# A change to a kernel

A Trainium2 kernel in raw Bass. Each change is traced through the code before it is run; then its result is given, and at the end why.

## The inputs

From the reference program:

~~~python
D_MODEL = 1024
BATCH = 1
SEQ = 512
DEPTH = 2
HEAD_DIM = 64
SSD_WIDTH = D_MODEL // 2
SSD_HEADS = SSD_WIDTH // HEAD_DIM
SSD_GROUPS = 2
SSD_STATE = 128
SSD_CONV = 4
SSD_CHUNK = 128
SSD_CONV_DIM = SSD_WIDTH + 2 * SSD_GROUPS * SSD_STATE
SB_WIDTH = D_MODEL // 4
SB_HEADS = SB_WIDTH // HEAD_DIM
SB_BLOCK = 128
NSA_WIDTH = D_MODEL // 4
NSA_HEADS = NSA_WIDTH // HEAD_DIM
CMP_LEN = 32
CMP_STRIDE = 16
SEL_BLOCK = 64
SEL_TOPK = 16
WINDOW = 512
NSA_QBLOCK = 128
FORCE_SCORE = 1e9
MIX_WIDTH = SSD_WIDTH + SB_WIDTH + NSA_WIDTH
ROT_DIM = HEAD_DIM // 4
ROPE_THETA = 500000.0
PEER_HEADS = 8
N_KEYS = 128
N_EXPERTS = N_KEYS * N_KEYS
PEER_TOPK = 16
PEER_QDIM = 256
PEER_TOKEN_BLOCK = 128
NORM_EPS = 1e-6
IN_SIZES = (SSD_WIDTH, SSD_CONV_DIM, SSD_HEADS, 3 * SB_WIDTH, NSA_WIDTH, 6 * HEAD_DIM, 3 * NSA_HEADS)
IN_DIM = sum(IN_SIZES)
IN_SPLITS = tuple(sum(IN_SIZES[:i + 1]) for i in range(len(IN_SIZES) - 1))
kernel_name = "hybrid_ssd_stickbreak_nsa_peer"
def setup_inputs(seed: int = 0) -> dict:
    key = jax.random.key(seed)
    ks = jax.random.split(key, 24)
    L, D = DEPTH, D_MODEL
    nrm = lambda k, shape, scale: jax.random.normal(k, shape, jnp.float32) * scale
    dt0 = jnp.exp(jax.random.uniform(ks[5], (L, SSD_HEADS), jnp.float32, math.log(1e-3), math.log(1e-1)))
    return {
        "x": nrm(ks[0], (BATCH, SEQ, D), 1.0),
        "norm1_w": 1.0 + nrm(ks[1], (L, D), 0.02),
        "w_in": nrm(ks[2], (L, D, IN_DIM), D ** -0.5),
        "conv_w": nrm(ks[3], (L, SSD_CONV, SSD_CONV_DIM), SSD_CONV ** -0.5),
        "conv_b": nrm(ks[4], (L, SSD_CONV_DIM), 0.02),
        "dt_bias": dt0 + jnp.log(-jnp.expm1(-dt0)),
        "a_log": jnp.log(jax.random.uniform(ks[6], (L, SSD_HEADS), jnp.float32, 1.0, 16.0)),
        "d_skip": 1.0 + nrm(ks[7], (L, SSD_HEADS), 0.02),
        "ssd_norm_w": 1.0 + nrm(ks[8], (L, SSD_WIDTH), 0.02),
        "sb_out_w": 1.0 + nrm(ks[9], (L, SB_WIDTH), 0.02),
        "nsa_q_norm_w": 1.0 + nrm(ks[10], (L, HEAD_DIM), 0.02),
        "nsa_k_norm_w": 1.0 + nrm(ks[11], (L, 3, HEAD_DIM), 0.02),
        "nsa_cmp_pos": nrm(ks[12], (L, 2, CMP_LEN, HEAD_DIM), 0.1),
        "nsa_cmp_w": nrm(ks[13], (L, 2, CMP_LEN * HEAD_DIM, HEAD_DIM), (CMP_LEN * HEAD_DIM) ** -0.5),
        "nsa_out_w": 1.0 + nrm(ks[14], (L, NSA_WIDTH), 0.02),
        "w_out": nrm(ks[15], (L, MIX_WIDTH, D), MIX_WIDTH ** -0.5),
        "norm2_w": 1.0 + nrm(ks[16], (L, D), 0.02),
        "peer_w_q": nrm(ks[17], (L, D, PEER_HEADS * PEER_QDIM), D ** -0.5),
        "peer_sub_keys": nrm(ks[18], (L, 2, N_KEYS, PEER_QDIM // 2), (PEER_QDIM // 2) ** -0.5),
        "peer_u": nrm(ks[19], (L, N_EXPERTS, D), D ** -0.5),
        "peer_v": nrm(ks[20], (L, N_EXPERTS, D), (PEER_HEADS * PEER_TOPK) ** -0.5),
    }
def setup_inputs(seed=0):
    import zlib
    import numpy as np
    out = dict(_drawn_inputs(seed))
    spreads = {}
    factors = {'conv_b': 2.833,
     'd_skip': 6.479,
     'ssd_norm_w': 3.981,
     'sb_out_w': 5.266,
     'nsa_q_norm_w': 5.759,
     'nsa_k_norm_w': 6.968,
     'nsa_out_w': 5.031,
     'norm2_w': 8.0}
    for name, (base, spread) in spreads.items():
        noise = np.random.default_rng([zlib.crc32(name.encode()), seed]).standard_normal(out[name].shape)
        drawn = base * np.exp(spread * noise) if base else spread * noise
        out[name] = __import__('jax').numpy.asarray(drawn.astype(out[name].dtype))
    for name, factor in factors.items():
        out[name] = (out[name] * factor).astype(out[name].dtype)
    return out
~~~

## The kernel

This version passes the check below. Parts that the changes do not touch are left out, as marked.

~~~python
from contextlib import ExitStack
import numpy as np
import concourse.bass as bass
from concourse import mybir
DEPTH, SEQ, D, P = 2, 512, 1024, 128
BLOCKS = SEQ // P
KT = D // P
HD = 64
SSD_W, SSD_H, SSD_N, TAPS = 512, 8, 128, 4
SB_H, NSA_H = 4, 4
CMP_LEN, CMP_STRIDE, CMP_PAD = 32, 16, 32
PEER_H, TOPK, KEYS = 8, 16, 128
EXPERTS = KEYS * KEYS
SLOTS = PEER_H * TOPK
# ... lines 15 to 20 left out
S_XS, S_B, S_C, S_Z, S_SBQ, S_SBK, S_VB, S_NA, S_CMP, S_OUT, S_Q = 0, 2, 3, 4, 6, 7, 8, 10, 12, 13, 17
W_SLOTS = 25
W_RING = 3
GROUPS = [(0, 0, 2), (0, 2, 2), (1, 0, 2), (1, 2, 2)]
# ... lines 25 to 63 stand in the diff
    return out
ROW_OF = placement()
CONST, PARAM = {}, {}
def packed(pieces, table):
    at, parts = 0, []
    for name, piece in pieces.items():
        piece = np.asarray(piece, np.float32)
        table[name] = (at, at + piece.shape[-1])
# ... lines 72 to 74 left out
def constants():
    i = np.arange(P)
    row, col = i[:, None], i[None, :]
    last = np.arange(CMP_PAD) * CMP_STRIDE + CMP_LEN - 1
# ... lines 79 to 186 left out
ORDER = [{name: i for i, (name, *_) in enumerate(p)} for p in PHASES]
assert all(len(o) == len(p) for o, p in zip(ORDER, PHASES))
def slots(n):
    work = np.array([max(cost) + .5 for _, *cost in PHASES[n]])
    lo, route, hi = beside(n)
    at, out = ORDER[n]["r0"], []
    for part, lo, hi in ((work[:at], lo, route), (work[at:], route, hi)):
# ... lines 194 to 201 stand in the diff
        for i in range(GROUPS_OF_FOUR + 2):
            at = lo + 1 + (hi - lo - 1) * i / (GROUPS_OF_FOUR + 2)
            if i < GROUPS_OF_FOUR:
                out += [(f"h{b}.{i}", at), (f"s{b}.{i}", at)]
            if 0 <= i - 1 < GROUPS_OF_FOUR:
                out.append((f"w{b}.{i - 1}", at))
# ... lines 208 to 216 stand in the diff
def trunk(nc, x_dram, const_dram, param_dram, w_dram, u_dram, v_dram, out_dram):
    fp32, u32 = mybir.dt.float32, mybir.dt.uint32
    ALU, ACT, AX = mybir.AluOpType, mybir.ActivationFunctionType, mybir.AxisListType
    V, S, T, G = nc.vector, nc.scalar, nc.tensor, nc.gpsimd
    ctx = ExitStack()
    with ctx:
        def sb(name, shape, dt=fp32):
            return ctx.enter_context(nc.sbuf_tensor(name, shape, dt))
        fixed_consts = CONST["tri"][0]
# ... lines 226 to 228 left out
        def const(name):
            lo, hi = CONST[name]
            return consts[:, lo:hi] if hi <= fixed_consts else part("consts", hi - lo, lo - fixed_consts)
        def param(name):
            lo, hi = PARAM[name]
            return params[:, lo:hi]
        h2, rows = sb("h2", [P, D]), sb("rows", [P, ROWS, D])
        dots, gel, wgt = (sb(n, [P, 2, SLOTS]) for n in ("dots", "gel", "wgt"))
        idx = sb("idx", [P, 2, 2 * SLOTS], u32)
# ... lines 238 to 245 left out
        at = [0]
# ... lines 247 to 257 left out
        def part(name, n, skip=0):
            lo = lo_of[name] + skip
# ... lines 260 to 262 left out
        ident, iota, iota16 = const("ident"), const("iota"), const("iota")[:, 0:TOPK]
# ... lines 264 to 267 left out
        early_X = pairs(part("X", 2 * D))
# ... lines 269 to 275 left out
        first_keyT, weightT = sb("first_keyT", [P, P]), arena[:, 2 * KEYS * P:2 * KEYS * P + P]
# ... lines 277 to 305 left out
        at_r = [0]
# ... lines 307 to 319 left out
        BANKS = 6
        banks = [ctx.enter_context(nc.psum_tensor(f"bank{i}", [P, 512], fp32)) for i in range(BANKS)]
        sems = {}
        def sig(name):
            if name not in sems:
                sems[name] = ctx.enter_context(nc.semaphore(name))
            return sems[name]
        placed, taken, free_in = {}, [0] * BANKS, [-1000] * (BANKS - 1)
        def take(pe, name, done, n=None):
# ... lines 329 to 336 stand in the diff
                pe.wait_ge(sig(f"bank{n}_free"), taken[n])
            taken[n] += 1
            placed[name] = (n, taken[n])
            return banks[n]
        def full(ins, name):
            return ins.then_inc(sig(f"bank{placed[name][0]}_full"), 1)
        def wait_full(eng, name):
            n, count = placed[name]
            eng.wait_ge(sig(f"bank{n}_full"), count)
            return banks[n]
        def freed(ins, name):
            return ins.then_inc(sig(f"bank{placed[name][0]}_free"), 1)
        def wait_freed(eng, name):
            n, count = placed[name]
            eng.wait_ge(sig(f"bank{n}_free"), count)
# ... lines 352 to 357 left out
        class InOrder:
            def __init__(self, eng, name):
                self.eng, self.sem, self.n = eng, sig(name), 0
# ... lines 361 to 364 left out
            def upto(self, n):
                self.eng.wait_ge(self.sem, n)
            def __call__(self, ins):
                self.upto(self.put(ins))
        class Phases:
            def __init__(self, names, slot_of, tracks):
                self.names, self.slot_of = names, slot_of
                self.tracks = [[t, next(t, None)] for t in tracks]
                self.done = 0
            def run(self, count):
                while self.done < count:
                    for track in self.tracks:
                        while track[1] == self.names[self.done]:
                            track[1] = next(track[0], None)
                    self.done += 1
                if count == len(self.names):
                    assert all(at is None for _, at in self.tracks), self.tracks
            def after(self, slot):
                self.run(int((self.slot_of <= slot).sum()))
            def all(self):
# ... lines 385 to 396 stand in the diff
        quarter = [slice(b * 256, (b + 1) * 256) for b in range(4)]
        def wide(n, kb):
            _, f, nb = GROUPS[n]
            return min(nb, f + nb - kb) * P
        def col_of(n, kb):
            return kb // 2 * 512 + kb % 2 * GROUPS[n][2] * P
        def banked(n):
            _, f, nb = GROUPS[n]
            return [[(kb, col_of(n, kb) - col_of(n, lo), wide(n, kb)) for kb in range(lo, min(lo + 2, f + nb))] for lo in range(0, f + nb, 2)]
# ... lines 406 to 415 stand in the diff
            return rows[:, row]
        def wait_rows_used(eng, s):
            if KIND[s] == "u":
                eng.wait_ge(sig("u_used"), NTH_OF_KIND[s] + 1)
            elif BY_VECTOR[NTH_OF_KIND[s]]:
# ... lines 421 to 430 stand in the diff
            l, f, nb = GROUPS[n]
            W = nb * P
# ... lines 433 to 454 left out
            def tokens(name, b, i, done, width=256):
# ... lines 456 to 458 left out
                for k in range(KT):
                    last = T.matmul(out[:, 0:width], HT[:, k, blk[b]], cols(i)[:, k, 0:width], start=(k == 0), stop=(k == KT - 1))
                full(last, f"{n}.{name}")
            def head():
                for b in range(nb):
# ... lines 464 to 471 stand in the diff
                    if j == 0:
                        for b in range(nb):
                            for half in range(2):
                                wait_freed(pe, f"{n}.h{b}{half}")
# ... lines 476 to 483 left out
            def ssd():
# ... lines 485 to 501 left out
                for b in range(nb):
                    for g_ in range(2):
# ... lines 504 to 507 left out
                        for h in range(4):
                            at_h = 8 * b + 4 * g_ + h
# ... lines 510 to 518 left out
                    if f or b:
                        out = take(pe, f"{n}.yo{b}", f"ya{b}")
                        wait_freed(pe, f"{n}.st{b - 1}" if b else f"{n - 1}.st{GROUPS[n - 1][2] - 1}")
# ... lines 522 to 651 left out
            def attention():
                for k in range(8 * nb + 5):
# ... lines 654 to 671 left out
                    if 0 <= k - 5 < 8 * nb:
# ... lines 673 to 677 left out
                        lo = HD * (i // NSA_H)
# ... lines 679 to 682 left out
            def out_():
# ... lines 684 to 696 left out
                for k in range(2 * PEER_H + 2):
                    yield f"r{k}"
                    if k == 0:
                        for b in range(nb):
                            for half in range(2):
                                wait_freed(pe, f"{n}.n{b}{half}")
                    if k < 2 * PEER_H:
                        features("q", k, S_Q + k // 2, f"r{k + 1}")
                    if k >= 2:
                        m = k - 2
                        out = take(pe, f"{n}.sc{m}", f"r{m + 3}")
                        wait_freed(pe, f"{n}.q{m}")
                        for b in range(nb):
                            last = T.matmul(out[:, blk[b]], qT[m % 2][:, blk[b]], param("keys")[:, m % 2 * P:(m % 2 + 1) * P],
# ... lines 711 to 745 stand in the diff
                        for half in range(2):
# ... lines 747 to 763 stand in the diff
                    i = before(t)[0]
                    if at_t == by_tensor[0]:
                        pe.wait_ge(sig("x_done"), b)
                    pe.wait_ge(sig("diag"), i + 1)
                    row = wait_row(pe, s)
                    for half in range(2):
                        at_h = slice(half * 512, (half + 1) * 512)
# ... lines 771 to 780 stand in the diff
            here = slice(f * P, f * P + W)
            def copy(dst, src, **k):
                return S.activation(dst, src, ACT.Copy, **k)
            def squares(dst, src, name, b):
                return S.activation(dst, src, ACT.Square, accum_out=sm["ss" + name][:, b:b + 1])
            def rstd(name, width, hi, lo=0):
                out = sm["rs" + name][:, lo:hi]
                chain(S.activation(out, sm["ss" + name][:, lo:hi], ACT.Ln, scale=1.0 / width, bias=const("eps")))
                return S.activation(out, out, ACT.Exp, scale=-0.5)
            def diagonal(name, b, at_d):
                made(copy(dg[:, at_d + b], ident, scale=sm["rs" + name][:, b:b + 1]), "diag" + name)
            def head():
# ... lines 793 to 800 stand in the diff
                    if l == 0:
                        act.wait_ge(sig(f"x_in{f // 2}"), 16)
# ... lines 803 to 910 left out
            def stick_w():
                for h in range(SB_H):
                    yield f"sw{h}"
                    bank = wait_full(act, f"{n}.so{h}")
                    at_h = SSD_W + h * HD
# ... lines 916 to 938 left out
            def keys():
                for b in range(nb):
                    yield f"ne{b}"
# ... lines 942 to 949 stand in the diff
                yield "ke"
                bank = wait_full(act, f"{n}.kt")
                freed(copy(kbd, bank[:, 0:64]), f"{n}.kt")
# ... lines 953 to 958 left out
            def attention():
                for k in range(2, 8 * nb + 5):
                    yield f"t{k}"
                    if k - 2 < 8 * nb:
# ... lines 963 to 969 left out
                        freed(S.activation(probs[j % 2][:, 0:width], wait_full(act, f"{n}.s{j}")[:, 0:width], ACT.Exp,
# ... lines 971 to 986 left out
            def out_():
# ... lines 988 to 998 left out
                for k in range(1, 2 * PEER_H + 3):
# ... lines 1000 to 1006 left out
                    if k >= 3:
# ... lines 1008 to 1011 left out
                        freed(copy(sc_s[m % 2][:, 0:nb].rearrange("p b k -> p (b k)"), bank[:, 0:W]), f"{n}.sc{m}")
                yield "g1"
# ... lines 1014 to 1035 stand in the diff
                            ins = S.activation(hot[:, t], iota, ACT.Abs, scale=-1.0, bias=first_keyT[:, at_t:at_t + 1])
                        chain(ins)
                        made(S.activation(hot, hot, ACT.Relu, scale=-1.0, bias=1.0), "hot1")
# ... lines 1039 to 1082 stand in the diff
            def tt(out, in0, in1, op=ALU.mult):
                return V.tensor_tensor(out, in0, in1, op)
            def evacuate(name, b, weight):
                for half in range(2):
                    bank = wait_full(dve, f"{n}.{name}{b}{half}")
                    freed(tt(HT[:, 4 * half:4 * half + 4, blk[b]], bank[:].rearrange("p (k t) -> p k t", k=4),
                             over(param(weight)[:, 4 * half:4 * half + 4], P)), f"{n}.{name}{b}{half}")
            def head():
                for b in range(nb):
# ... lines 1092 to 1099 stand in the diff
                    yield f"cv{i}"
                    tap = lambda t: param("conv_w")[:, i * TAPS + t:i * TAPS + t + 1]
                    wait_freed(dve, f"{n}.f{i}")
# ... lines 1103 to 1105 left out
                    for t in range(1, TAPS):
                        ins = V.scalar_tensor_tensor(xbc[:, i, 0:W], xin[:, i, t:t + W], tap(t), xbc[:, i, 0:W], ALU.mult, ALU.add)
# ... lines 1108 to 1113 left out
            def ssd():
# ... lines 1115 to 1147 left out
                for b in range(nb):
# ... lines 1149 to 1158 left out
                    if f or b:
                        bank = wait_full(dve, f"{n}.yo{b}")
                        dve.wait_ge(sig("ed"), nth(n, "ed", 1))
                        chain(tt(y, y, wait_full(dve, f"{n}.yd{b}")[:], ALU.add))
# ... lines 1163 to 1165 left out
                    else:
                        freed(tt(y, wait_full(dve, f"{n}.yd{b}")[:], y, ALU.add), f"{n}.yd{b}")
# ... lines 1168 to 1359 left out
            def route():
                for k in range(4, 23):
                    yield f"r{k}"
                    rows = []
                    m, c, d = k - 4, cand_at(k), cand_at(k - 1)
                    if m < 2 * PEER_H:
                        h, half = divmod(m, 2)
# ... lines 1367 to 1380 left out
                    if m < 2 * PEER_H:
                        h, half = divmod(m, 2)
# ... lines 1383 to 1394 left out
                first, second = picked[:, 0, 0:nb], picked[:, 1, 0:nb]
                chain(V.scalar_tensor_tensor(second, first, float(KEYS), second, ALU.mult, ALU.add))
                made(V.tensor_scalar(idx[:, n % 2, 0:nb * SLOTS], second.rearrange("p b s -> p (b s)"), float(l * EXPERTS), None, ALU.add), "idx")
                yield "g2"
                dve.wait_ge(sig("g_exp"), nth(n, "g_exp", 1))
                some = slice(0, PEER_H * nb)
                by_h = lambda name: sm[name][:, some].rearrange("p (b h) -> p b h", b=nb)
                chain(V.tensor_reduce(by_h("gsum"), g3, AX.X, ALU.add))
                chain(V.reciprocal(sm["grec"][:, some], sm["gsum"][:, some]))
# ... lines 1404 to 1449 stand in the diff
                    if at_s == 0:
                        dve.wait_ge(sig("rs5"), nth(m, "rs5", 1))
                        dve.wait_ge(sig("gate"), nth(m, "gate", 1))
                        dve.wait_ge(sig("n2w_in"), 16 * (GROUPS[m][0] + 1))
# ... lines 1454 to 1457 left out
                    row = wait_row(dve, s)
                    if at_s == 0 and b >= 2:
# ... lines 1460 to 1471 stand in the diff
                if KIND[s] == "v":
                    t, b, at_t = v_slot(s)
                    Xb = x_of(b)
                    if BY_VECTOR[t]:
                        row = wait_row(dve, s)
                        dve.wait_ge(sig("weights"), (b * SLOTS + at_t) // TOPK + 1)
                        if before(t)[1]:
                            dve.wait_ge(sig("v_used_vector"), before(t)[1])
                        made(V.scalar_tensor_tensor(Xb, row, wgt[:, b % 2, at_t:at_t + 1], Xb, ALU.mult, ALU.add), "v_used_vector")
                    if at_t == SLOTS - 1:
# ... lines 1482 to 1491 stand in the diff
            heads = lambda t: t.rearrange("p (h d) -> p h d", d=HD)
            def all_():
# ... lines 1494 to 1502 stand in the diff
                else:
                    made(G.memset(xin[:, :, 0:TAPS - 1], 0.0), "carry")
                if f + nb < BLOCKS:
                    yield "xt0"
                    wait_freed(pool, f"{n}.f7")
                    G.tensor_copy(tail, xin[:, :, W:W + TAPS - 1]).then_inc(sig("tail"), 1)
                    pool.wait_ge(sig("tail"), tails(n))
# ... lines 1510 to 1545 stand in the diff
                        for row in range(at_r, at_r + 2):
# ... lines 1547 to 1562 stand in the diff
            for n, (l, f, nb) in enumerate(GROUPS):
                for i in range(W_SLOTS):
                    at_n = n * W_SLOTS + i
                    if n and i == 0 and l > GROUPS[n - 1][0]:
                        sy.wait_ge(sig("gate"), nth(n, "gate", 0))
                        sy.dma_start(params[:], param_dram[l, :, 0:few]).then_inc(sig("params_in"), 16)
# ... lines 1569 to 1575 stand in the diff
                        sy.dma_start(params[:], param_dram[0, :, 0:few]).then_inc(sig("params_in"), 16)
                    if at_n >= W_RING:
                        m, j = divmod(at_n - W_RING, W_SLOTS)
                        wait_full(sy, f"{m}.{slot_end(GROUPS[m][2])[j]}")
                    sy.dma_start(w_ring[:, at_n % W_RING], w_dram[l, i]).then_inc(sig(f"w_in{at_n % W_RING}"), 16)
# ... lines 1581 to 1588 stand in the diff
            for b in range(BLOCKS):
                sy.wait_ge(sig(f"out{b}"), 16)
        with nc.Block() as block:
            @block.tensor
            def _(pe):
                tensor_program(pe)
            @block.scalar
            def _(act):
                scalar_program(act)
            @block.vector
            def _(dve):
                vector_program(dve)
            @block.gpsimd
            def _(pool):
                pool_program(pool)
            @block.sync
            def _(sy):
# ... lines 1606 to 1620 left out
~~~

## The check

Each version is built for the chip and then run in the instruction-level simulator with its race detector on. The run must end, and the outputs must be finite and agree with the reference within bounds. A version can fail by a data race, a semaphore race, a deadlock, NaN or inf, wrong values, a read of memory that it has not written, or a refusal by the build. The simulator fills memory that was never written with NaN and refuses most reads of bytes that still belong to an earlier tile.

## Change 1, to the kernel above

~~~diff
--- before.py
+++ after.py
@@ -25,39 +25,53 @@
 STEPS = len(GROUPS)
 MOST = 2 * P
 STAGE = 2 * SLOTS
-STAGES = [("u", 0, 1), ("u", 1, None), ("v", 1, 2), ("u", 2, 3), ("u", 3, None), ("v", 3, None)]
-GATHERS = STAGE * len(STAGES)
-DENSE = 2
+DENSE_STEP = 2
+LAG = TOPK + 4
 FOUR, GROUPS_OF_FOUR = 4, P // 4
 ROWS, DIAG_RING = 12, 5
 BESIDE_HOTS, BESIDE_STREAM, STREAM = 10, 6, 3
 EARLY = 40
-DIAG_LEAD, POOL_LAG = 2, 8
+DIAG_LEAD, POOL_LAG = 2, 4
 ALONE = 18
+def gathers():
+    out = []
+    for t in range(DENSE_STEP * STAGE + LAG):
+        out.append(("u", *divmod(t, STAGE), t))
+        if t >= LAG:
+            out.append(("v", *divmod(t - LAG, STAGE), t))
+    out += [("u", *divmod(t, STAGE), t) for t in range(DENSE_STEP * STAGE + LAG, STEPS * STAGE)]
+    return out + [("v", STEPS - 1, r, STEPS * STAGE + r) for r in range(STAGE)]
+GATHER = gathers()
+GATHERS = len(GATHER)
+KIND = [kind for kind, *_ in GATHER]
 def beside(n):
-    at = [e for e, (_, _, m) in enumerate(STAGES) if m == n][0]
-    lo, hi = STAGE * at + (2 if STAGES[at][0] == "u" else 8), STAGE * (at + 1) - 16
-    return lo, lo + (hi - lo) * 58 // 100, hi
-def of_vector(e, r):
-    n = STAGES[e][2]
-    if r < ALONE:
-        return True
-    if n is None:
-        return r % 4 == 3
-    return r % 8 != 0 if STAGE * e + r < beside(n)[1] else r % 3 == 0
-KIND = [STAGES[s // STAGE][0] for s in range(GATHERS)]
+    lo, hi = STAGE * (n - 1) + LAG + 2, STAGE * n - (3 if n <= DENSE_STEP else 14)
+    return lo, lo + (hi - lo) * (54 if n <= DENSE_STEP else 78) // 100, hi
+def of_vector(m, r, slot):
+    if m == STEPS - 1:
+        return r < ALONE or r % 4 == 3
+    n = slot // STAGE + 1
+    lo, route, _ = beside(n)
+    return r % 2 == 1 if lo <= slot < route else r % 16 == 15
 NTH_OF_KIND = [KIND[:s].count(KIND[s]) for s in range(GATHERS)]
-V_SLOTS = [s for s in range(GATHERS) if KIND[s] == "v"]
-BY_VECTOR = [of_vector(s // STAGE, s % STAGE) for s in V_SLOTS]
+BY_VECTOR = [of_vector(m, r, slot) for kind, m, r, slot in GATHER if kind == "v"]
 VECTOR_SUMS = [0, *(int(n) for n in np.cumsum(BY_VECTOR))]
+TIME = [slot - .5 if s + 1 < GATHERS and GATHER[s + 1][3] == slot else slot for s, (*_, slot) in enumerate(GATHER)]
+U_AT, V_AT = ([s for s in range(GATHERS) if KIND[s] == kind] for kind in "uv")
+HEADS = STEPS * STAGE // TOPK
+GELU_AT = {U_AT[TOPK * h + TOPK - 1] + 1: h for h in range(HEADS)}
+WEIGHTS_AT = {U_AT[TOPK * h + TOPK + 1] if h < HEADS - 1 else U_AT[-1] + 2: h for h in range(HEADS)}
+def rows_for(s):
+    kind, m, r, slot = GATHER[s]
+    if slot < DENSE_STEP * STAGE + LAG:
+        return range(6) if kind == "u" else range(6, ROWS)
+    if kind == "v":
+        return range(ROWS)
+    return range(BESIDE_HOTS if m == DENSE_STEP or r < EARLY else BESIDE_STREAM)
 def placement():
     had, uses, out = [None] * ROWS, [0] * ROWS, []
     for s in range(GATHERS):
-        e, r = divmod(s, STAGE)
-        rows = ROWS
-        if STAGES[e][0] == "u":
-            rows = BESIDE_HOTS if STAGES[e][2] is not None or r < EARLY else BESIDE_STREAM
-        row = min(range(rows), key=lambda i: -1 if had[i] is None else had[i])
+        row = min(rows_for(s), key=lambda i: -1 if had[i] is None else had[i])
         uses[row] += 1
         out.append((row, uses[row], had[row]))
         had[row] = s
@@ -194,8 +208,8 @@
         out += list(lo + (np.cumsum(part) - part) / part.sum() * (hi - lo))
     return np.array(out)
 SLOT_OF = [np.arange(len(PHASES[0])) / 100 - 100] + [slots(n) for n in range(1, STEPS)]
-def dense_phases(d):
-    first = STAGE * [e for e, (kind, m, _) in enumerate(STAGES) if kind == "u" and m == 2 * d][0]
+def dense_phases():
+    first = STAGE * DENSE_STEP
     out = []
     for b, lo, hi in ((0, first + 162, first + STAGE - 4), (1, first + STAGE + 2, first + STAGE + EARLY + 3)):
         out += [(f"x{b}", lo), (f"xt{b}", lo), (f"xe{b}", lo)]
@@ -208,9 +222,9 @@
     lo, hi = first + STAGE + EARLY + 4, first + 2 * STAGE + 4
     out += [(f"d{j}", lo + (hi - lo) * j / (KEYS // 2)) for j in range(KEYS // 2)]
     return out + [("xa", hi + 1)]
-DENSE_PHASES = [dense_phases(d) for d in range(DENSE)]
-DENSE_SLOT = [np.array([at for _, at in p]) for p in DENSE_PHASES]
-DENSE_ORDER = [{name: i for i, (name, _) in enumerate(p)} for p in DENSE_PHASES]
+DENSE_PHASES = dense_phases()
+DENSE_SLOT = np.array([at for _, at in DENSE_PHASES])
+DENSE_ORDER = {name: i for i, (name, _) in enumerate(DENSE_PHASES)}
 PER = dict(carry=1, conv=8, xbc=8, dtp=1, dt_log=1, dtA=1, acs=1, ed=1, sb_ln=4, softplus=4, sqq=1, rsq=1, sqc=1, rsc=1, roped=1, sgate=1,
            cmp_z=1, k2=1, cmp_e=1, cmp_p=1, rs5=1, top=16, g_sub=1, g_exp=1, gate=1, idx=1)
 PER_BLOCK = dict(diag1=1, x_dt=1, x_dec=1, xskip=1, y=1, diag2=1, diag3=1, diag4=1, diag5=1, row_max=8, att_o=8, nsa_y=1, h2=1)
@@ -329,8 +343,8 @@
             if n is None:
                 n = free_in.index(min(free_in))
                 run = name.split(".")[0]
-                if run[0] == "d":
-                    free_in[n] = DENSE_SLOT[int(run[1:])][DENSE_ORDER[int(run[1:])][done]]
+                if run == "dense":
+                    free_in[n] = DENSE_SLOT[DENSE_ORDER[done]]
                 else:
                     free_in[n] = SLOT_OF[int(run)][ORDER[int(run)][done]]
             if taken[n]:
@@ -385,12 +399,24 @@
                 self.run(len(self.names))
         def trunk_run(n, tracks):
             return Phases([name for name, *_ in PHASES[n]], SLOT_OF[n], tracks)
-        def dense_run(d, tracks):
-            return Phases([name for name, _ in DENSE_PHASES[d]], DENSE_SLOT[d], tracks)
-        def starts(s):
-            e, r = divmod(s, STAGE)
-            n = STAGES[e][2] if r == 0 else None
-            return n, STAGES[e][1] // 2 if n is not None and STAGES[e][0] == "u" else None
+        def dense_run(tracks):
+            return Phases([name for name, _ in DENSE_PHASES], DENSE_SLOT, tracks)
+        class Beside:
+            def __init__(self, trunk_tracks, dense_track):
+                self.trunk_tracks, self.dense_track, self.runs = trunk_tracks, dense_track, []
+                trunk_run(0, trunk_tracks(0)).all()
+            def starts(self, s):
+                kind, m, r, _ = GATHER[s]
+                if kind == "u" and r == 0 and m + 1 < STEPS:
+                    self.runs.append(trunk_run(m + 1, self.trunk_tracks(m + 1)))
+                    if m == DENSE_STEP and self.dense_track:
+                        self.runs.append(dense_run([self.dense_track()]))
+            def after(self, time):
+                for run in self.runs:
+                    run.after(time)
+            def all(self):
+                for run in self.runs:
+                    run.all()
         def over(scalars, n):
             return scalars.unsqueeze(len(scalars.shape)).to_broadcast([*scalars.shape, n])
         blk = [slice(b * P, (b + 1) * P) for b in range(BLOCKS)]
@@ -406,10 +432,10 @@
         def before(v):
             return v - VECTOR_SUMS[v], VECTOR_SUMS[v]
         def u_slot(s):
-            return NTH_OF_KIND[s], *divmod(NTH_OF_KIND[s], SLOTS)
+            _, m, r, _ = GATHER[s]
+            return NTH_OF_KIND[s], 2 * m + r // SLOTS, r % SLOTS
         def v_slot(s):
-            t = NTH_OF_KIND[s]
-            return t, 2 * STAGES[s // STAGE][1] + t % STAGE // SLOTS, t % SLOTS
+            return u_slot(s)
         def wait_row(eng, s):
             row, use, _ = ROW_OF[s]
             eng.wait_ge(sig(f"row_in{row}"), 16 * use)
@@ -421,10 +447,8 @@
                 eng.wait_ge(sig("v_used_vector"), before(NTH_OF_KIND[s])[1] + 1)
             else:
                 eng.wait_ge(sig("v_used"), before(NTH_OF_KIND[s])[0] + 1)
-        def stream_use(d, j):
-            return d * len(range(j % STREAM, KEYS // 2, STREAM)) + j // STREAM + 1
-        def wait_down(eng, d, pairs_of_rows):
-            eng.wait_ge(sig("down"), d * (KEYS // 2) + pairs_of_rows)
+        def wait_down(eng, pairs_of_rows):
+            eng.wait_ge(sig("down"), pairs_of_rows)
         def tails(n):
             return sum(f + nb < BLOCKS for _, f, nb in GROUPS[:n + 1])
         def tensor_tracks(pe, n):
@@ -464,8 +488,7 @@
                     yield f"n1t{b}"
                     if n == 0 and b == 0:
                         pe.wait_ge(sig("consts_in"), 16)
-                    if f == 0 and b == 0:
-                        pe.wait_ge(sig("more_consts_in"), 16 * (l + 1))
+                        pe.wait_ge(sig("more_consts_in"), 16)
                     turned("h", b, x_of(f + b), lambda k: ("diag1", 0), "n1e")
                 for j, (what, *at_u) in enumerate(units(nb)):
                     yield f"u{j}"
@@ -711,35 +734,33 @@
                                             start=True, stop=True)
                         full(last, f"{n}.sc{m}")
             return [head(), ssd(), stick_z(), stick_r(), stick_o(), keys(), compressed(), attention(), out_()]
-        def tensor_dense(pe, d):
-            m = 2 * d
+        def tensor_dense(pe):
             for b in range(2):
                 yield f"xt{b}"
-                out = take(pe, f"d{d}.x{b}", f"xe{b}")
-                pe.wait_ge(sig("weights"), PEER_H * (2 * m + b + 1))
-                pe.wait_ge(sig("decoded"), 2 * d + b + 1)
+                out = take(pe, f"dense.x{b}", f"xe{b}")
+                pe.wait_ge(sig("weights"), PEER_H * (2 * DENSE_STEP + b + 1))
+                pe.wait_ge(sig("decoded"), b + 1)
                 for i in range(2):
                     T.transpose(out[:, blk[i]], keys_of[:, i], ident)
-                full(T.transpose(out[:, blk[2]], wgt[:, b], ident), f"d{d}.x{b}")
+                full(T.transpose(out[:, blk[2]], wgt[:, b], ident), f"dense.x{b}")
                 for i in range(GROUPS_OF_FOUR):
                     yield f"s{b}.{i}"
-                    at_g = (2 * d + b) * GROUPS_OF_FOUR + i
-                    out = take(pe, f"d{d}.s{b}.{i}", f"w{b}.{i}")
+                    at_g = b * GROUPS_OF_FOUR + i
+                    out = take(pe, f"dense.s{b}.{i}", f"w{b}.{i}")
                     pe.wait_ge(sig("hot1"), at_g + 1)
                     pe.wait_ge(sig("hot2"), at_g + 1)
                     for t in range(FOUR):
                         last = T.matmul(out[:, blk[t]], hots[i % 2][:, 0, t], hots[i % 2][:, 1, t], start=True, stop=True)
-                    full(last, f"d{d}.s{b}.{i}")
+                    full(last, f"dense.s{b}.{i}")
             for j in range(KEYS // 2):
                 yield f"d{j}"
                 if j == 0:
-                    outs = [take(pe, f"d{d}.a{half}", "xa") for half in range(2)]
+                    outs = [take(pe, f"dense.a{half}", "xa") for half in range(2)]
                     sums = [[acc[:, 0:512], acc[:, 512:1024]], outs]
                     for b in range(2):
-                        wait_freed(pe, f"d{d}.s{b}.{GROUPS_OF_FOUR - 1}")
-                    if d:
-                        pe.wait_ge(sig("x_done"), 2 * m)
-                pe.wait_ge(sig(f"stream{j % STREAM}"), 16 * stream_use(d, j))
+                        wait_freed(pe, f"dense.s{b}.{GROUPS_OF_FOUR - 1}")
+                    pe.wait_ge(sig("x_done"), 2 * DENSE_STEP)
+                pe.wait_ge(sig(f"stream{j % STREAM}"), 16 * (j // STREAM + 1))
                 for i in range(2):
                     key, row = 2 * j + i, rows[:, BESIDE_STREAM + 2 * (j % STREAM) + i]
                     for b in (1, 0):
@@ -747,17 +768,12 @@
                             last = T.matmul(sums[b][half][:, 0:512], gates[b][:, key], row[:, 512 * half:512 * half + 512],
                                             start=(key == 0), stop=(key == KEYS - 1))
                             if key == KEYS - 1 and b:
-                                full(last, f"d{d}.a{half}")
+                                full(last, f"dense.a{half}")
                 made(last, "down")
         def tensor_program(pe):
-            trunk_run(0, tensor_tracks(pe, 0)).all()
-            run = spread = None
+            beside_them = Beside(lambda n: tensor_tracks(pe, n), lambda: tensor_dense(pe))
             for s in range(GATHERS):
-                n, d = starts(s)
-                if n is not None:
-                    run = trunk_run(n, tensor_tracks(pe, n))
-                if d is not None:
-                    spread = dense_run(d, [tensor_dense(pe, d)])
+                beside_them.starts(s)
                 if KIND[s] == "v" and not BY_VECTOR[NTH_OF_KIND[s]]:
                     t, b, at_t = v_slot(s)
                     by_tensor = [q for q in range(SLOTS) if not BY_VECTOR[t - at_t + q]]
@@ -771,10 +787,8 @@
                         last = T.matmul(acc[:, at_h], diag[:, i % DIAG_RING], row[:, at_h],
                                         start=(at_t == by_tensor[0]), stop=(at_t == by_tensor[-1]))
                     made(last, "v_used")
-                run.after(s)
-                spread.after(s)
-            run.all()
-            spread.all()
+                beside_them.after(TIME[s])
+            beside_them.all()
         def scalar_tracks(act, n, chain):
             l, f, nb = GROUPS[n]
             W = nb * P
@@ -793,8 +807,7 @@
                 yield "n1a"
                 if n == 0:
                     act.wait_ge(sig("consts_in"), 16)
-                if f == 0:
-                    act.wait_ge(sig("more_consts_in"), 16 * (l + 1))
+                    act.wait_ge(sig("more_consts_in"), 16)
                 if l:
                     act.wait_ge(sig("x_done"), f + nb)
                 for b in range(nb):
@@ -942,8 +955,8 @@
                     bank = wait_full(act, f"{n}.nt{b}")
                     copy(nqT[:, :, blk[b]], bank[:, 0:256].rearrange("p (a t) -> p a t", a=2), scale=SCALE)
                     freed(copy(nkT[:, :, blk[f + b]], bank[:, 256:512].rearrange("p (a t) -> p a t", a=2)), f"{n}.nt{b}")
-                if f == 0:
-                    act.wait_ge(sig("cache_zero"), l + 1)
+                if n == 0:
+                    act.wait_ge(sig("cache_zero"), 1)
                 bank = wait_full(act, f"{n}.kc")
                 freed(copy(kcvcT[:, here], bank[:, 0:W]), f"{n}.kc")
             def compressed():
@@ -1014,22 +1027,22 @@
                 act.wait_ge(sig("g_sub"), nth(n, "g_sub", 1))
                 made(S.activation(g[:, n % 2, 0:nb * SLOTS], g[:, n % 2, 0:nb * SLOTS], ACT.Exp), "g_exp")
             return [head(), conv(), ssd(), stick_l(), stick_e(), stick_w(), norms(), keys(), compressed(), attention(), attended(), out_()]
-        def scalar_dense(act, d, chain):
-            n = 2 * d + 1
+        def scalar_dense(act, chain):
+            n = DENSE_STEP + 1
             for b in range(2):
                 yield f"xe{b}"
-                bank = wait_full(act, f"d{d}.x{b}")
-                if d or b:
-                    act.wait_ge(sig("hot2"), (2 * d + b) * GROUPS_OF_FOUR)
+                bank = wait_full(act, f"dense.x{b}")
+                if b:
+                    act.wait_ge(sig("hot2"), b * GROUPS_OF_FOUR)
                 S.activation(first_keyT[:], bank[:, 0:P], ACT.Copy)
                 S.activation(second_keyT[b], bank[:, P:2 * P], ACT.Copy)
-                freed(S.activation(weightT, bank[:, 2 * P:3 * P], ACT.Copy), f"d{d}.x{b}")
-                wait_freed(act, f"d{d}.x{b}")
+                freed(S.activation(weightT, bank[:, 2 * P:3 * P], ACT.Copy), f"dense.x{b}")
+                wait_freed(act, f"dense.x{b}")
                 for i in range(GROUPS_OF_FOUR + 1):
                     if i < GROUPS_OF_FOUR:
                         yield f"h{b}.{i}"
                         if i >= 2:
-                            wait_full(act, f"d{d}.s{b}.{i - 2}")
+                            wait_full(act, f"dense.s{b}.{i - 2}")
                         hot = hots[i % 2][:, 0]
                         for t in range(FOUR):
                             at_t = FOUR * i + t
@@ -1039,44 +1052,40 @@
                     if i:
                         yield f"w{b}.{i - 1}"
                         if i == 1 and b == 0:
-                            act.wait_ge(sig("spilled"), 16 * (d + 1))
+                            act.wait_ge(sig("spilled"), 16)
                             wait_freed(act, f"{n}.n11")
                         if i == 1 and b == 1:
                             act.wait_ge(sig("gate"), nth(n, "gate", 1))
-                        bank = wait_full(act, f"d{d}.s{b}.{i - 1}")
+                        bank = wait_full(act, f"dense.s{b}.{i - 1}")
                         four = slice(FOUR * (i - 1), FOUR * i)
                         freed(S.activation(gates[b][:, :, four].rearrange("p i t -> p t i"), bank[:].rearrange("p (t i) -> p t i", t=FOUR), ACT.Copy),
-                              f"d{d}.s{b}.{i - 1}")
+                              f"dense.s{b}.{i - 1}")
         def scalar_program(act):
             chain = InOrder(act, "scalar_chain")
-            trunk_run(0, scalar_tracks(act, 0, chain)).all()
-            run = spread = None
+            beside_them = Beside(lambda n: scalar_tracks(act, n, chain), lambda: scalar_dense(act, chain))
             for s in range(GATHERS):
-                n, d = starts(s)
-                if n is not None:
-                    run = trunk_run(n, scalar_tracks(act, n, chain))
-                if d is not None:
-                    spread = dense_run(d, [scalar_dense(act, d, chain)])
-                if s % TOPK == 0 and s and KIND[s - 1] == "u":
-                    u, b, at_s = u_slot(s - TOPK)
+                beside_them.starts(s)
+                if s in GELU_AT:
+                    u, b, at_s = u_slot(U_AT[TOPK * GELU_AT[s]])
                     act.wait_ge(sig("u_used"), u + TOPK)
                     if b >= 2:
                         act.wait_ge(sig("weights"), u // TOPK + 1 - 2 * PEER_H)
                     made(S.activation(gel[:, b % 2, at_s:at_s + TOPK], dots[:, b % 2, at_s:at_s + TOPK], ACT.Gelu), "gelu")
-                ahead = s + DIAG_LEAD
-                for v in (range(s, ahead + 1) if s % STAGE == 0 else (ahead,)):
-                    if v < GATHERS and v // STAGE == s // STAGE and KIND[v] == "v" and not BY_VECTOR[NTH_OF_KIND[v]]:
-                        t, b, at_t = v_slot(v)
+                if KIND[s] == "v":
+                    first = NTH_OF_KIND[s] if GATHER[s][1:3] in ((0, 0), (STEPS - 1, 0)) else NTH_OF_KIND[s] + DIAG_LEAD
+                    for t in range(first, min(NTH_OF_KIND[s] + DIAG_LEAD + 1, len(V_AT))):
+                        if BY_VECTOR[t] or GATHER[V_AT[t]][1] // (STEPS - 1) > GATHER[s][1] // (STEPS - 1):
+                            continue
+                        _, b, at_t = v_slot(V_AT[t])
                         i = before(t)[0]
                         act.wait_ge(sig("weights"), (b * SLOTS + at_t) // TOPK + 1)
-                        wait_down(act, b // 4, KEYS // 2)
+                        if b // 2 == STEPS - 1:
+                            wait_down(act, KEYS // 2)
                         if i >= DIAG_RING:
                             act.wait_ge(sig("v_used"), i - DIAG_RING + 1)
                         made(S.activation(diag[:, i % DIAG_RING], ident, ACT.Copy, scale=wgt[:, b % 2, at_t:at_t + 1]), "diag")
-                run.after(s)
-                spread.after(s)
-            run.all()
-            spread.all()
+                beside_them.after(TIME[s])
+            beside_them.all()
         def vector_tracks(dve, n, chain):
             l, f, nb = GROUPS[n]
             W = nb * P
@@ -1092,8 +1101,7 @@
                     yield f"n1e{b}"
                     if b == 0:
                         dve.wait_ge(sig("params_in"), 16 * (l + 1))
-                        if f == 0:
-                            dve.wait_ge(sig("more_consts_in"), 16 * (l + 1))
+                        dve.wait_ge(sig("more_consts_in"), 16)
                     evacuate("h", b, "n1w")
             def conv():
                 for i in range(KT):
@@ -1404,46 +1412,40 @@
                 made(tt(g3, g3, over(by_h("grec"), TOPK)), "gate")
             return [head(), conv(), ssd(), stick(), keys(), compressed(), attention(), attended(), out_(), route()]
         vector_picks = [0] * 3
-        def vector_dense(dve, d, chain):
-            m = 2 * d
+        def vector_dense(dve, chain):
             for b in range(2):
                 yield f"x{b}"
                 if b:
-                    wait_full(dve, f"d{d}.s0.{GROUPS_OF_FOUR - 1}")
-                chosen = idx[:, m % 2, b * SLOTS:(b + 1) * SLOTS]
+                    wait_full(dve, f"dense.s0.{GROUPS_OF_FOUR - 1}")
+                chosen = idx[:, DENSE_STEP % 2, b * SLOTS:(b + 1) * SLOTS]
                 V.tensor_scalar(keys_int[:, 0], chosen, 7, KEYS - 1, ALU.logical_shift_right, ALU.bitwise_and)
                 chain(V.tensor_scalar(keys_int[:, 1], chosen, KEYS - 1, None, ALU.bitwise_and))
                 made(V.tensor_copy(keys_of, keys_int), "decoded")
                 for i in range(GROUPS_OF_FOUR):
                     yield f"h{b}.{i}"
                     if i == 0:
-                        wait_freed(dve, f"d{d}.x{b}")
+                        wait_freed(dve, f"dense.x{b}")
                     if i >= 2:
-                        wait_full(dve, f"d{d}.s{b}.{i - 2}")
+                        wait_full(dve, f"dense.s{b}.{i - 2}")
                     for t in range(FOUR):
                         at_t = FOUR * i + t
                         ins = V.tensor_scalar(hots[i % 2][:, 1, t], iota, second_keyT[b][:, at_t:at_t + 1], weightT[:, at_t:at_t + 1],
                                               ALU.is_equal, ALU.mult)
                     made(ins, "hot2")
             yield "xa"
-            dve.wait_ge(sig("x_back"), 16 * (d + 1))
-            wait_down(dve, d, KEYS // 2)
+            dve.wait_ge(sig("x_back"), 16)
+            wait_down(dve, KEYS // 2)
             halves = [slice(512 * half, 512 * half + 512) for half in range(2)]
             for half, at_h in enumerate(halves):
-                bank = wait_full(dve, f"d{d}.a{half}")
-                freed(V.tensor_tensor(early_X[:, 1, at_h], bank[:], early_X[:, 1, at_h], ALU.add), f"d{d}.a{half}")
+                bank = wait_full(dve, f"dense.a{half}")
+                freed(V.tensor_tensor(early_X[:, 1, at_h], bank[:], early_X[:, 1, at_h], ALU.add), f"dense.a{half}")
             for at_h in halves:
                 made(V.tensor_tensor(early_X[:, 0, at_h], acc[:, at_h], early_X[:, 0, at_h], ALU.add), "x_done")
         def vector_program(dve):
             chain = InOrder(dve, "vector_chain")
-            trunk_run(0, vector_tracks(dve, 0, chain)).all()
-            run = spread = None
+            beside_them = Beside(lambda n: vector_tracks(dve, n, chain), lambda: vector_dense(dve, chain))
             for s in range(GATHERS):
-                n, d = starts(s)
-                if n is not None:
-                    run = trunk_run(n, vector_tracks(dve, n, chain))
-                if d is not None:
-                    spread = dense_run(d, [vector_dense(dve, d, chain)])
+                beside_them.starts(s)
                 if KIND[s] == "u":
                     u, b, at_s = u_slot(s)
                     m = b // 2
@@ -1460,12 +1462,12 @@
                         dve.wait_ge(sig("gelu"), (b - 1) * PEER_H)
                     made(V.tensor_tensor_reduce(out=row, in0=row, in1=h2[:], scale=1.0, scalar=0.0, op0=ALU.mult,
                                                 op1=ALU.add, accum_out=dots[:, b % 2, at_s:at_s + 1]), "u_used")
-                if s % TOPK == 1 and s > TOPK and KIND[s - 2] == "u":
-                    u, b, at_s = u_slot(s - 1 - TOPK)
+                if s in WEIGHTS_AT:
+                    u, b, at_s = u_slot(U_AT[TOPK * WEIGHTS_AT[s]])
                     m = b // 2
                     dve.wait_ge(sig("gelu"), u // TOPK + 1)
-                    if at_s == 0 and m % 2:
-                        wait_full(dve, f"d{m // 2}.x{b % 2}")
+                    if at_s == 0 and m == DENSE_STEP + 1:
+                        wait_full(dve, f"dense.x{b % 2}")
                     at_g = u % STAGE
                     made(V.tensor_tensor(wgt[:, b % 2, at_s:at_s + TOPK], gel[:, b % 2, at_s:at_s + TOPK],
                                          g[:, m % 2, at_g:at_g + TOPK], ALU.mult), "weights")
@@ -1482,10 +1484,8 @@
                         dve.wait_ge(sig("v_used"), before(t + 1)[0])
                         dve.wait_ge(sig("v_used_vector"), before(t + 1)[1])
                         made(V.tensor_tensor(Xb, acc[:], Xb, ALU.add), "x_done")
-                run.after(s)
-                spread.after(s)
-            run.all()
-            spread.all()
+                beside_them.after(TIME[s])
+            beside_them.all()
         def pool_tracks(pool, n, chain):
             l, f, nb = GROUPS[n]
             W = nb * P
@@ -1494,9 +1494,6 @@
                 yield "n1b"
                 if n == 0:
                     pool.wait_ge(sig("consts_in"), 16)
-                if l and not f:
-                    pool.wait_ge(sig("x_done"), BLOCKS * l - 2)
-                if not f:
                     made(G.memset(kcvcT, 0.0), "cache_zero")
                 if f:
                     made(G.tensor_copy(xin[:, :, 0:TAPS - 1], tail), "carry")
@@ -1510,36 +1507,30 @@
             return [all_()]
         def pool_program(pool):
             chain = InOrder(pool, "pool_chain")
-            trunk_run(0, pool_tracks(pool, 0, chain)).all()
-            run = None
+            beside_them = Beside(lambda n: pool_tracks(pool, n, chain), None)
             for s in range(GATHERS):
-                n, _ = starts(s)
-                if n is not None:
-                    run = trunk_run(n, pool_tracks(pool, n, chain))
-                e, r = divmod(s, STAGE)
-                kind, m, beside_n = STAGES[e]
+                beside_them.starts(s)
+                kind, m, r, _ = GATHER[s]
                 if r == 0 and kind == "u":
                     pool.wait_ge(sig("idx"), m + 1)
                 row, use, had = ROW_OF[s]
                 if had is not None:
                     wait_rows_used(pool, had)
-                if kind == "v" and row >= BESIDE_STREAM and (had is None or had // STAGE < e):
-                    wait_down(pool, m // 2, KEYS // 2 - STREAM + (row - BESIDE_STREAM) // 2 + 1)
+                if kind == "v" and m == STEPS - 1 and row >= BESIDE_STREAM and (had is None or GATHER[had][1:3] < (m, 0) or KIND[had] == "u"):
+                    wait_down(pool, KEYS // 2 - STREAM + (row - BESIDE_STREAM) // 2 + 1)
                 pool.indirect_dma_start(
                     out=rows[:, row, :], out_offset=None, in_=u_dram if kind == "u" else v_dram,
                     in_offset=bass.IndirectOffsetOnAxis(ap=idx[:, m % 2, r:r + 1], axis=0),
                 ).then_inc(sig(f"row_in{row}"), 16)
-                if beside_n is not None:
-                    run.after(s - POOL_LAG)
-                    if r == STAGE - 1:
-                        run.all()
+                beside_them.after(TIME[s] - POOL_LAG)
+            beside_them.all()
         def sync_program(sy):
             xb = x_dram.rearrange("o (b p) d -> (o p) b d", p=P)
             ob = out_dram.rearrange("o (b p) d -> (o p) b d", p=P)
             more = part("consts", sizes["consts"])
-            def stream(d):
+            def stream():
                 table = v_dram.rearrange("(l i j) d -> l i (j d)", l=DEPTH, i=KEYS)
-                last_of = {row: s for s, (row, _, _) in enumerate(ROW_OF) if STAGES[s // STAGE] == ("u", 2 * d + 1, None)}
+                last_of = {row: s for s, (row, _, _) in enumerate(ROW_OF) if GATHER[s][:2] == ("u", DENSE_STEP + 1)}
                 for j in range(KEYS // 2):
                     at_r = BESIDE_STREAM + 2 * (j % STREAM)
                     if j < STREAM:
@@ -1547,16 +1538,14 @@
                             if row in last_of:
                                 wait_rows_used(sy, last_of[row])
                         if at_r + 2 > BESIDE_HOTS:
-                            wait_full(sy, f"d{d}.s1.{GROUPS_OF_FOUR - 2}")
-                            wait_full(sy, f"d{d}.s1.{GROUPS_OF_FOUR - 1}")
+                            wait_full(sy, f"dense.s1.{GROUPS_OF_FOUR - 2}")
+                            wait_full(sy, f"dense.s1.{GROUPS_OF_FOUR - 1}")
                     else:
-                        wait_down(sy, d, j - STREAM + 1)
-                    sy.dma_start(rows[:, at_r:at_r + 2], table[d, :, 2 * j * D:2 * (j + 1) * D].rearrange("i (j d) -> i j d", j=2)
+                        wait_down(sy, j - STREAM + 1)
+                    sy.dma_start(rows[:, at_r:at_r + 2], table[GROUPS[DENSE_STEP][0], :, 2 * j * D:2 * (j + 1) * D].rearrange("i (j d) -> i j d", j=2)
                                  ).then_inc(sig(f"stream{j % STREAM}"), 16)
                     if j == STREAM + 10:
                         sy.dma_start(early_X, ob[:, 0:2]).then_inc(sig("x_back"), 16)
-                        if d == 0:
-                            sy.dma_start(more, const_dram[:, fixed_consts:]).then_inc(sig("more_consts_in"), 16)
             sy.dma_start(early_X, xb[:, 0:2]).then_inc(sig("x_in0"), 16)
             sy.dma_start(consts[:], const_dram[:, 0:fixed_consts]).then_inc(sig("consts_in"), 16)
             sy.dma_start(more, const_dram[:, fixed_consts:]).then_inc(sig("more_consts_in"), 16)
@@ -1569,7 +1558,7 @@
                     if n and i == 22 and l > GROUPS[n - 1][0]:
                         sy.wait_ge(sig("h2"), nth(n, "h2", 0))
                         sy.dma_start(n2w_wide[:], param_dram[l, :, few:]).then_inc(sig("n2w_in"), 16)
-                    if n % 2 and i == 20:
+                    if n == DENSE_STEP + 1 and i == 20:
                         sy.wait_ge(sig("h2"), 2 * n)
                         sy.dma_start(ob[:, 0:2], early_X).then_inc(sig("spilled"), 16)
                     if n == 0 and i == 1:
@@ -1581,8 +1570,7 @@
                     if n == 0 and i == 8:
                         sy.dma_start(n2w_wide[:], param_dram[0, :, few:]).then_inc(sig("n2w_in"), 16)
                         sy.dma_start(later_X[:], xb[:, 2:4]).then_inc(sig("x_in1"), 16)
-                if n % 2:
-                    stream(n // 2)
+            stream()
             for b in range(BLOCKS):
                 sy.wait_ge(sig("x_done"), BLOCKS * (DEPTH - 1) + max(b + 1, 2))
                 sy.dma_start(ob[:, b], x_of(b)).then_inc(sig(f"out{b}"), 16)
~~~

### Trace

1. Hunks in order.
 - Config: `STAGES` becomes the list `GATHER`, v trailing u by `LAG` = 20 slots. New `beside`, `of_vector`, `rows_for`, `TIME`, `GELU_AT`, `WEIGHTS_AT`; `DENSE` = 2 becomes one dense step, 2.
 - `dense_phases`: `first = STAGE * DENSE_STEP`; offsets kept. One table.
 - `take`: the "dense" prefix. `Beside` drives the trunk and dense runs by slot time.
 - `u_slot`, `v_slot`, `wait_down`: indices. `stream_use` removed.
 - Tensor, scalar, vector: `d` removed; `more_consts_in` waits on 16; `cache_zero` at n == 0 only.
 - Scalar diag lead, gelu and weights triggers: new positions.
 - Pool: memset of `kcvcT` once, its `x_done` wait removed; `wait_down` only for step 3.
 - Sync: one `stream()`, one spill, no reload of `more`.

2. Gather list. u slots 0..531 come alone or with v of slot t-20 (steps 0 and 1, 512 of them). Then come u 532..1023, then v of step 3 (256). The total is 1024 + 768 = 1792. Step 2 has no v and is the dense step. `u_slot` gives the block as 2m + r//128, so v number 512 has b = 6, consistent with `x_done`: four from v, two from dense, two more. Final outputs wait 6, 6, 7, 8: met.

3. Does a v read its weight too soon? Head h is weighted at u number 16h+17, slot 16h+17. Its first v is at slot 16h+20. Scalar looks 2 ahead, so it waits at slot 16h+18. The gelu sits right after u 16h+15. The order on each engine is consistent. The last head: gelu at `U_AT[-1] + 1`, weights at `U_AT[-1] + 2`, needed at r = 240.

4. Are `dots`, `gel`, `wgt` (parity of b) overwritten early? `dve.wait_ge(sig("gelu"), (b - 1) * PEER_H)` covers dots. The scalar's `weights` wait covers gel. For b up to 3, wgt of block b+2 is written from slot 128b+273, after vector waited `v_used` for block b at slot 128b+147, and `v_used` follows the diag reads; for blocks 6 and 7 vector waits for `dense.x{b % 2}` instead.

5. Does `idx` of parity n%2 get rewritten while step n-2's v gathers run? Those end at slot 256(n-1)+19. Vector's `x_done` for them follows `v_used` and `row_in`, before the route of trunk n. Ordered.

6. Rows. u uses 0..5 and v uses 6..11 up to slot 531; then u uses 0..9 or 0..5. Every reuse of a gather's row by a later gather goes through `wait_rows_used(pool, had)`. If the hot buffers lie in rows 10 and 11, as `at_r + 2 > BESIDE_HOTS` suggests, their last v readers are covered by trunk 3's `x_done` >= 4 wait on scalar.

7. Removed pool wait. The memset of `kcvcT` now runs only at n == 0, so there is no later pool write of `kcvcT` to order. Layer 1 keeps old finite values in later columns; whether masks hide them stands in left-out lines.

8. Now the dense schedule against trunk 3. `beside(3)`: lo = 256*2 + 20 + 2 = 534, hi = 768 - 14 = 754, route = 534 + 220*78//100 = 534 + 171 = 705. In `slots`, work before `r0` fills 534 to 705 and `r0` lies at 705. Before the change, step 3 began at 770 with hi 1008, so route was 770 + 238*58//100 = 908, which is first + 140. It is now first + 193.

9. Dense slots: `(0, first + 162, first + STAGE - 4)` gives lo = 674, hi = 764. Then `at = lo + 1 + (hi - lo - 1) * i / (GROUPS_OF_FOUR + 2)` steps by 89/34 = 2.62 from 675. `h0.0` and `s0.0` sit at 675; `h0.1` and `w0.0` at 677.6. Before the change the same offset (first + 162) lay 22 slots after `r0`; now it lies 31 before it.

10. What does scalar do at `w0.0`? `act.wait_ge(sig("spilled"), 16)`, then `wait_freed(act, f"{n}.n11")` with n = 3. `Beside.after` runs, at time 678, trunk phases with slots up to 678, then dense phases up to 678. So scalar issues this wait before all its trunk 3 phases in 679..705 and cannot go past it in its own queue.

11. Who raises `spilled`? Sync, at n == 3, i == 20. Before that it must pass i = 19, whose ring wait is on the end of slot 16, the last of the four output-projection slots (`S_OUT` = 13, `S_Q` = 17). So the projection of trunk 3 must have run. It needs the attended outputs, which scalar helps to make.

12. Who frees 3.n11? Vector's `evacuate("n", ...)`, after tensor turns block 1. Its shared pattern takes a diagonal made by scalar (`diagonal`, with `rs5` from `rstd`). Tensor's `r0` opens with `wait_freed(pe, f"{n}.n{b}{half}")`, so these phases stand just before `r0` in the order. The `n` phase names are left out, but 27.4 of the 171 slots (16 % of the work) lie between 677.6 and `r0`. For scalar to have finished its part by 678, all that work would have to follow the last diagonal and precede `r0`; only the transposes and evacuations of two blocks remain there.

13. Could the wait be met by another route? `spilled` is raised only by sync and `n11` only by its evacuation. Scalar is one in-order program, and the missing `rs5`/`diag5` instructions sit behind the blocked wait. A cycle follows: scalar `w0.0` -> sync spill or vector evacuation -> tensor -> scalar's norm-2 phases after `w0.0`. No timing changes the issue order.

14. Remaining places. Step 2's trunk is safe: no dense run starts before u of step 2, as `m == DENSE_STEP` shows. `n2w_wide` for layer 1 waits `h2` = 4, reached at slot 384, ahead of trunk 2's route at 278 + 231*54//100 = 402. Output stores and `x_back` follow the spill.

15. Weighing. Indices, counters and buffer parities hold. The one fault is the unmoved `first + 162` against a route start moved to first + 193. It puts a scalar wait before the instructions that must satisfy it. The exact phase placement is unprinted, leaving a small doubt. The forecast is a deadlock in the dense step beside trunk 3.

Verdict before the run: it deadlocks (chance of passing: 9 in 100).

### Result

The version deadlocked.

~~~text
DeadlockException: Deadlock detected!
simulate(): machine quiescent with 21 timeline(s) still parked — deadlock:
  Core 0: PE waits for ACT, ACT waits for SP, SP waits for PE.
  Core 0: PE is stuck at I-5556 (Matmult, kernel.py:703): bank3_free (Sem110) is 110 and must be >= 111. ACT I-10597 (Activation, kernel.py:797) would add 1, but comes 3 instructions after I-10593, where ACT is stuck; 22 more instructions would add to it.
  Core 0: ACT is stuck at I-10593 (EventSemaphore, just before kernel.py:1061): spilled (Sem177) is 0 and must be >= 16. SP I-27549 (DMACopy, kernel.py:1563) would add 16, but comes 4 instructions after I-27541, where SP is stuck.
  Core 0: SP is stuck at I-27541 (DMACopy, kernel.py:1569): bank2_full (Sem105) is 109 and must be >= 111. PE I-5573 (Matmult, kernel.py:753) would add 1, but comes 13 instructions after I-5556, where PE is stuck; 22 more instructions would add to it.
  Core 0: DVE is stuck at I-17943 (EventSemaphore, just before kernel.py:1093): att_o (Sem125) is 63 and must be >= 64. PE I-5559 (Matmult, kernel.py:703) would add 1, but comes 3 instructions after I-5556, where PE is stuck.
  Core 0: PL is stuck at I-24996 (RegisterMove, just before kernel.
~~~

## Trying a fix

Steps 9 to 13 found this fault. ACT sits at `spilled` (0 of 16), SP at `bank2_full` (109 of 111), PE at `bank3_free` (110 of 111). `r0` must again precede 674; a share of 54 gives 534 + 118 = 652, restoring the former 22-slot lead.

~~~diff
--- before.py
+++ after.py
@@ -47,5 +47,5 @@
 def beside(n):
     lo, hi = STAGE * (n - 1) + LAG + 2, STAGE * n - (3 if n <= DENSE_STEP else 14)
-    return lo, lo + (hi - lo) * (54 if n <= DENSE_STEP else 78) // 100, hi
+    return lo, lo + (hi - lo) * 54 // 100, hi
 def of_vector(m, r, slot):
     if m == STEPS - 1:
~~~

Trunk 3's output projection and second norm now stand in each engine's order before `xe0` at 674 and `w0.0`, so scalar no longer waits ahead of work it owes. `r0` at first + 140 matches the kernel before the change. The work before it is packed into 118 slots, and it still lies beyond slot 640, where vector starts step 2's second block. A fault in the later dense or layer-1 code could have been hidden; a pass is likelier. Chance of passing: 77 in 100.

The patched version passed the check.

The run confirms the order at this share; the patched version was not run on a chip. The patch cures the fault and removes no wait. It gives up the share 78: the work before `r0` gets 118 slots, not 171. "`r0` must again precede 674" is too strong, since `first + 162` could move instead. The try says that the work before `r0` lies beyond slot 640; that holds for `r0` itself at 652, while the work before it starts at 534. Its norm-2 placement rests on left-out names.

## Why change 1 failed

Scalar's dense step issues a wait before the scalar instructions that must satisfy it. The deciding rule comes from the code: `Beside.after` issues phases by slot time, and each engine runs its program in order. Before the change, `first + 162` was 930 against a route start of 908, and that protected these lines.

The in-order engine queues would form the same wait cycle on a chip, so it would hang there too (not run).

The trace in hindsight. Steps 9 and 10 decided it: `w0.0` at 677.6 against `r0` at 705.

Step 13 is false in one link: "tensor -> scalar's norm-2 phases after `w0.0`". The message shows PE held earlier, for a scalar Activation (I-10597) three instructions behind the block. `att_o` stands at 63 of 64, and the missing increment is PE's own I-5559, so tensor had not finished attention. Step 11 named that dependence correctly.

Step 12 rested on left-out phase names, as it said; the hot-row location in step 6 and the `h2` slot 384 in step 14 were guesses. The doubt in step 7 about old `kcvcT` values is settled for the check: the patched version clears it once too.

To carry over. When phases of several runs are merged by computed slot times, recheck every fixed offset against each start time that the change moved. Confirm that no engine issues a wait ahead of an instruction of its own on which that wait depends, directly or through other engines.
